# A change to a kernel

A Trainium2 kernel in Tile. Each change is traced through the code before it is run; then its result is given, and at the end why.

## The inputs

From the reference program:

~~~python
D_MODEL = 1024
BATCH = 1
SEQ = 512
DEPTH = 1
ATTN_HEADS = 8
ATTN_HD = 64
ATTN_WIDTH = ATTN_HEADS * ATTN_HD
DILATED_PATTERNS = ((128, 1), (512, 4), (2048, 16))
ATTN_BLOCK = 128
DN_HEADS = 4
DN_KD = 128
DN_VD = 128
DN_QK_WIDTH = DN_HEADS * DN_KD
DN_V_WIDTH = DN_HEADS * DN_VD
DN_CONV_DIM = 2 * DN_QK_WIDTH + DN_V_WIDTH
CONV_K = 4
DN_CHUNK = 64
D_MIX = ATTN_WIDTH + DN_V_WIDTH
IN_SPLITS = (ATTN_WIDTH, 2 * ATTN_WIDTH, 3 * ATTN_WIDTH,
             3 * ATTN_WIDTH + DN_CONV_DIM,
             3 * ATTN_WIDTH + DN_CONV_DIM + DN_V_WIDTH,
             3 * ATTN_WIDTH + DN_CONV_DIM + DN_V_WIDTH + DN_HEADS)
IN_COLS = 3 * ATTN_WIDTH + DN_CONV_DIM + DN_V_WIDTH + 2 * DN_HEADS
N_EXPERTS = 32
TOP_K = 4
D_EXPERT = 1024
SWIGLU_LIMIT = 7.0
SWIGLU_ALPHA = 1.702
MOE_BLOCK = 128
NORM_EPS = 1e-6
kernel_name = 'hybrid_dilated_attn_gdn_moe_adaln'
_drawn_inputs = setup_inputs
def setup_inputs(seed: int = 0) -> dict:
    key = jax.random.key(seed)
    ks = jax.random.split(key, 20)
    D, L, E, F = D_MODEL, DEPTH, N_EXPERTS, D_EXPERT
    nrm = jax.random.normal
    return {
        'x': nrm(ks[0], (BATCH, SEQ, D), jnp.float32),
        'c': nrm(ks[1], (BATCH, D), jnp.float32),
        'w_ada': nrm(ks[2], (L, D, 6 * D), jnp.float32) * (0.5 * D ** -0.5),
        'b_ada': nrm(ks[3], (L, 6 * D), jnp.float32) * 0.02,
        'norm1_w': 1.0 + 0.05 * nrm(ks[4], (L, D), jnp.float32),
        'w_in': nrm(ks[5], (L, D, IN_COLS), jnp.float32) * (D ** -0.5),
        'conv_w': nrm(ks[6], (L, CONV_K, DN_CONV_DIM), jnp.float32) * 0.5,
        'A_log': jnp.log(jax.random.uniform(ks[7], (L, DN_HEADS), jnp.float32, 1.0, 16.0)),
        'dt_bias': jax.random.uniform(ks[8], (L, DN_HEADS), jnp.float32, -4.5, -2.5),
        'dn_norm_w': 1.0 + 0.05 * nrm(ks[9], (L, DN_VD), jnp.float32),
        'w_out': nrm(ks[10], (L, D_MIX, D), jnp.float32) * (D_MIX ** -0.5),
        'norm2_w': 1.0 + 0.05 * nrm(ks[11], (L, D), jnp.float32),
        'w_router': nrm(ks[12], (L, D, E), jnp.float32) * (D ** -0.5),
        'b_router': nrm(ks[13], (L, E), jnp.float32) * 0.01,
        'w1': nrm(ks[14], (L, E, D, 2 * F), jnp.float32) * (D ** -0.5),
        'b1': nrm(ks[15], (L, E, 2 * F), jnp.float32) * 0.01,
        'w2': nrm(ks[16], (L, E, F, D), jnp.float32) * (F ** -0.5),
        'b2': nrm(ks[17], (L, E, D), jnp.float32) * 0.01,
        'final_norm_w': 1.0 + 0.05 * nrm(ks[18], (D,), jnp.float32),
    }
def setup_inputs(seed=0):
    import zlib
    import numpy as np
    out = dict(_drawn_inputs(seed))
    spreads = {}
    factors = {'norm1_w': 3.339,
     'dn_norm_w': 4.469,
     'b_router': 30.47,
     'b1': 64.0,
     'b2': 64.0,
     'norm2_w': 5.017}
    for name, (base, spread) in spreads.items():
        noise = np.random.default_rng([zlib.crc32(name.encode()), seed]).standard_normal(out[name].shape)
        drawn = base * np.exp(spread * noise) if base else spread * noise
        out[name] = __import__('jax').numpy.asarray(drawn.astype(out[name].dtype))
    for name, factor in factors.items():
        out[name] = (out[name] * factor).astype(out[name].dtype)
    return out
~~~

## The kernel

This version passes the check below. Parts that the changes do not touch are left out, as marked.

~~~python
from contextlib import ExitStack, contextmanager
import math
import concourse.bass as bass
import concourse.tile as tile
from concourse import mybir
from concourse._compat import with_exitstack
F32 = mybir.dt.float32
F32R = mybir.dt.float32r
BF16 = mybir.dt.bfloat16
I32 = mybir.dt.int32
U32 = mybir.dt.uint32
AF = mybir.ActivationFunctionType
OP = mybir.AluOpType
AX = mybir.AxisListType
PSUM = bass.MemoryType.PSUM
DRAM = bass.MemoryType.DRAM
P = 128
T = 512
NTB = T // P
D = 1024
KT = D // P
NEG = -1.0e30
EPS = 1e-6
# ... lines 24 to 31 stand in the diff
for r in ROUNDS:
    COLS.append(list(range(len(RG), len(RG) + len(r))))
    RG += r
@with_exitstack
def tile_block(ctx: ExitStack, tc, x, c, w_ada, b_ada, norm1_w, w_in, conv_w, A_log, dt_bias, dn_norm_w,
               w_out, norm2_w, w_router, b_router, w1, b1, w2, b2, final_norm_w, tab, out):
    nc = tc.nc
    V, S, G, PE = nc.vector, nc.scalar, nc.gpsimd, nc.tensor
    x = x.rearrange("b t d -> (b t) d")
    out = out.rearrange("b t d -> (b t) d")
    w_ada, w_in, w_out = w_ada[0], w_in[0], w_out[0]
    const = ctx.enter_context(tc.tile_pool(name="const", bufs=1))
    dram = ctx.enter_context(tc.tile_pool(name="dram", bufs=1, space=DRAM))
    psx = ctx.enter_context(ExitStack())
    psm = psx.enter_context(tc.tile_pool(name="psm", bufs=1, space=PSUM))
# ... lines 47 to 53 left out
    ep = ex.enter_context(tc.tile_pool(name="ep", bufs=1, side="right"))
    def rawtile():
        return wp.tile([P, 2080], F32, name="raw", bufs=2)
    def bank(name, n=4):
        return psm.tile([P, n, 512 // n], F32, name=name, tag="x", bufs=6)
    flat = lambda t: t.rearrange("p a b -> p (a b)")
    def behind(i, name):
        tc.add_manual_dep(i, name, mybir.DependencyInfo(mybir.DependencyClass.NoSync, mybir.DependencyReason.DATA),
                          reason="order")
    @contextmanager
    def in_order(*engines):
        traced = nc.cur_bb.bb.instructions
        seen = {i.name for i in traced}
        yield
        kinds = {e.engine for e in engines}
        before = {}
        for i in nc.cur_bb.bb.instructions:
            if i.name in seen or i.engine not in kinds:
                continue
            if i.engine in before:
                behind(i, before[i.engine])
            before[i.engine] = i.name
    ident = const.tile([P, P], F32, name="ident")
    nc.sync.dma_start(ident, tab[:, 0:P])
    rows = ep.tile([120, P], F32, name="rows")
    S.dma_start(rows[0:8], c.rearrange("o (k p) -> (o k) p", p=P))
    S.dma_start(rows[8:56], b_ada.rearrange("o (k p) -> (o k) p", p=P))
    S.dma_start(rows[56:64], norm1_w.rearrange("o (k p) -> (o k) p", p=P))
    S.dma_start(rows[64:72], norm2_w.rearrange("o (k p) -> (o k) p", p=P))
    S.dma_start(rows[72:120], conv_w.rearrange("o j (k p) -> (o j k) p", p=P))
    xn = ep.tile([P, NTB, D], F32, name="xn")
# ... lines 85 to 88 left out
    epsc = const.tile([P, 1], F32, name="epsc")
    V.memset(epsc, EPS)
    mhalf = const.tile([P, 16], F32, name="mhalf")
    V.memset(mhalf, -0.5)
    cols = const.tile([P, 120], F32, name="cols")
    cond = const.tile([P, KT], F32, name="cond")
    S.activation(cond, mhalf[:, 0:KT], AF.Silu)
    pt = bank("cols_ps")
    PE.transpose(pt[:, 0, :120], rows, ident[:120, :120])
    V.tensor_copy(cols, pt[:, 0, :120])
    S.activation(cond, cols[:, 0:8], AF.Silu)
    hH = hp.tile([P, KT, T], F32R, name="hH")
    hL = hp.tile([P, KT, T], F32R, name="hL")
    xT = ep.tile([P, KT, T], F32, name="xT")
    st = const.tile([P, 16], F32, name="st")
    for b in range(NTB):
        S.activation(hL[:, 2 * b:2 * b + 2].rearrange("p k t -> p (k t)"), xn[:, b], AF.Square,
                     accum_out=st[:, b:b + 1])
        V.tensor_scalar(st[:, 4 + b:5 + b], st[:, b:b + 1], 1.0 / D, EPS, op0=OP.mult, op1=OP.add)
        G.tensor_tensor(st[:, 12 + b:13 + b], st[:, 4 + b:5 + b], mhalf[:, :1], op=OP.pow)
        V.tensor_scalar(xn[:, b], xn[:, b], st[:, 12 + b:13 + b], None, op0=OP.mult)
        for half in range(2):
            pt = bank("xT_ps")
            for i in range(4):
                k = half * 4 + i
                PE.transpose(pt[:, i], xn[:, b, k * P:(k + 1) * P], ident)
            S.copy(xT[:, half * 4:half * 4 + 4, b * P:(b + 1) * P], pt)
    def split(t, n, eng=V, pool=ws):
        wh = pool.tile([P, 2080], F32R, name="wH", bufs=2 if pool is ws else 1)[:, :n]
        wl = pool.tile([P, 2080], F32R, name="wL", bufs=2 if pool is ws else 1)[:, :n]
        for cs in (slice(0, n // 2), slice(n // 2, n)):
            S.copy(wh[:, cs], t[:, cs])
            eng.tensor_tensor(wl[:, cs], t[:, cs], wh[:, cs].bitcast(F32), op=OP.subtract)
# ... lines 122 to 132 left out
    first = [psm.tile([P, 512], F32, name="mm", bufs=2) for j in range(2)]
    def modulation(k0, tiles):
        pr = bank("row_ps", 1)[:, 0, 0:256]
        for kk in range(0, KT, 2):
# ... lines 137 to 140 left out
            for i in range(2):
                for q in range(4):
                    PE.matmul(pr[q * 32:q * 32 + 32], cond[:, kk + i:kk + i + 1].to_broadcast([P, 32]),
                              r[:, i, q // 2, q % 2 * 256:q % 2 * 256 + 256], start=(kk + i == 0), stop=(kk + i == KT - 1),
                              skip_group_check=True)
        row = ep.tile([P, 256], F32, name="row", bufs=2)
        S.copy(row, pr)
        pm = bank("acc_ps", 1)[:, 0, 0:8]
        for c in range(2):
            last = PE.matmul(pm[:, c:8:2], row[:, c * P:c * P + P], ident[:, 0:P:32], start=(c == 0), stop=(c == 1),
                             skip_group_check=True)
# ... lines 152 to 202 left out
    pcol, hmask = tabc[:, 160:163], tabc[:, 163:165]
# ... lines 204 to 206 left out
    iotaS = const.tile([P, P], BF16, name="iotaS")
# ... lines 208 to 221 left out
    dn = dx_.enter_context(tc.tile_pool(name="dn", bufs=1, side="right", reuse_waits="tile"))
# ... lines 223 to 230 left out
    tri, after = tabm[:, 0:P], tabm[:, P:2 * P]
# ... lines 232 to 261 left out
        S.activation(t, ps, AF.Copy, scale=w(3))
# ... lines 263 to 315 left out
        for _ in range(n):
# ... lines 317 to 323 left out
        pt = bank("tok")
# ... lines 325 to 333 left out
        pt = bank("chn")
# ... lines 335 to 338 left out
        live = []
# ... lines 340 to 347 left out
        for _ in range(3):
# ... lines 349 to 359 left out
    V.tensor_scalar(t0, t0, 1.0, None, op0=OP.add)
# ... lines 361 to 364 left out
    V.tensor_scalar(t3, t2, 1.0, None, op0=OP.add)
# ... lines 366 to 368 left out
    V.tensor_tensor(t2, t2, t3, op=OP.mult)
    V.tensor_tensor(t0, t0, t2, op=OP.subtract)
    V.scalar_tensor_tensor(t1, t1, 0.0, t0, op0=OP.max, op1=OP.add)
# ... lines 372 to 381 left out
    for ch in range(NTB):
# ... lines 383 to 396 left out
        pq = bank("pq")
# ... lines 398 to 404 left out
    pb = bank("pb")
# ... lines 406 to 434 left out
    for u in range(2):
# ... lines 436 to 446 left out
        av.append(dn.tile([P, NTB, 256], F32, name=f"av{u}"))
# ... lines 448 to 459 left out
    for _ in mods:
# ... lines 461 to 491 left out
    on = vtok
# ... lines 493 to 496 left out
    def delta():
# ... lines 498 to 524 left out
        for si in (1, 2):
# ... lines 526 to 528 left out
            for ch in range(NTB):
# ... lines 530 to 548 left out
                p2 = bank("p2")
# ... lines 550 to 565 left out
        for ch in range(NTB):
# ... lines 567 to 589 left out
            if ch:
                pq = bank("pq")
# ... lines 592 to 596 left out
            else:
                S.copy(on[:, ch], po)
# ... lines 599 to 601 left out
            for h in range(4):
                S.activation(t[:, h], o4[:, h], AF.Square, accum_out=so[:, 0, ch * 4 + h:ch * 4 + h + 1])
            V.tensor_scalar(so[:, 1, ns], so[:, 0, ns], 1.0 / P, EPS, op0=OP.mult, op1=OP.add)
            G.tensor_tensor(so[:, 2, ns], so[:, 1, ns], mhalf[:, :4], op=OP.pow)
            G.tensor_tensor(flat(o4), flat(o4), zs[:, ch, :512], op=OP.mult)
            yield
            late_.append((ch, o4, so[:, 2, ns, None].to_broadcast([P, 4, P])))
            if ch:
                finish(*late_.pop(0))
        finish(*late_.pop(0))
        for h in range(4):
            mH[4 + h], mL[4 + h] = mD[0][:, h], mD[1][:, h]
    def item(p, b, po):
# ... lines 615 to 617 left out
        for hh in range(2):
            rs = slice(64 * hh, 64 * hh + 64)
            ps = flat(bank("ps"))
            PE.matmul(ps[:, :n], aq[p][rs, b * P:b * P + P], ak[p][rs, :n], start=True, stop=True)
            pr = ap.tile([P, T], F32, name="pr", bufs=4)
            sc = ap.tile([P, 4], F32, name="sc", bufs=6)
            V.tensor_tensor_reduce(out=pr[:, :n], in0=nab[:, T - n:], in1=ps[:, :n], scale=1.0,
                                   scalar=3.0e38, op0=OP.add, op1=OP.min, accum_out=sc[:, 0:1])
            S.activation(pr[:, :n], pr[:, :n], AF.Exp, bias=sc[:, 0:1], scale=-1.0, accum_out=sc[:, 1:2])
            prs.append((pr, sc))
        yield
        for hh, (pr, sc) in enumerate(prs):
            V.reciprocal(sc[:, 2:3], sc[:, 1:2])
            if hh:
                S.mul(pr[:, :n], pr[:, :n], sc[:, 2:3])
            else:
                V.tensor_scalar(pr[:, :n], pr[:, :n], sc[:, 2:3], None, op0=OP.mult)
        yield
        pts = []
        for hh in range(2):
            pt = bank("pt")
            for i in range(b + 1):
                PE.transpose(pt[:, i], prs[hh][0][:, i * P:i * P + P], ident)
            pT = ap.tile([P, 4, P], F32, name="pT", bufs=4)
            S.copy(pT[:, :b + 1], pt[:, :b + 1])
            pts.append(pT)
# ... lines 644 to 648 left out
        if b == 0:
            mH[p] = mp.tile([P, T], F32R, name="mH", tag="h", bufs=8)
            mL[p] = mp.tile([P, T], F32R, name="mL", tag="h", bufs=8)
            S.copy(mH[p], flat(po))
            V.tensor_tensor(mL[p], flat(po), mH[p].bitcast(F32), op=OP.subtract)
    def attention():
        live = []
        for s in range(19):
            if s < 16:
                if s % 4 == 0:
                    po = bank("po")
                live.append(item(s // 4, NTB - 1 - s % 4, po))
# ... lines 661 to 664 left out
    def router():
        psb = bank("psb", 1)
        a2c = const.tile([P, KT], F32, name="a2c")
        for half in range(2):
            pt = bank("pt")
            for i in range(4):
                PE.transpose(pt[:, i], shift2[:, (half * 4 + i) * P:(half * 4 + i + 1) * P], ident)
            rT = tw("rT")
            S.copy(rT, pt)
# ... lines 674 to 678 left out
            for i in range(4):
                PE.transpose(pt[:, i], a2[:, (half * 4 + i) * P:(half * 4 + i + 1) * P], ident)
# ... lines 681 to 683 left out
        V.tensor_tensor(wr, wr, a2c[:, :, None].to_broadcast([P, KT, 32]), op=OP.mult)
    def merge(*gens):
        n = max(c for _, c in gens)
        got = [0.0] * len(gens)
        for s in range(n):
            for i, (g, c) in enumerate(gens):
                got[i] += c / n
                while got[i] >= 1.0 - 1e-9:
                    got[i] -= 1.0
                    next(g, None)
        for g, _ in gens:
            for _ in g:
                pass
    merge((delta(), 34), (attention(), 21), (router(), 2))
    apx.close()
    dx_.close()
    late = ctx.enter_context(tc.tile_pool(name="late", bufs=1, side="right", reuse_waits="tile"))
    op_ = wx.enter_context(tc.tile_pool(name="op", bufs=1, reuse_waits="tile"))
# ... lines 702 to 710 stand in the diff
        return pool.tile([P, 2048], F32, name="raw", bufs=n)
    W = {}
    def load(which, e, src, upto=8, after=None):
        ts = W.setdefault((which, e), [])
        for i in range(len(ts), min(upto, 8 if which == 1 else 4)):
            t = rawx()
            if after is not None:
                G.tensor_copy(t[0:1, 0:1], after)
            if which == 1:
                nc.sync.dma_start(t, src[i * P:(i + 1) * P, :])
            else:
                nc.sync.dma_start(t.rearrange("p (k n) -> p k n", k=2),
                                  src[2 * i * P:2 * (i + 1) * P, :].rearrange("(p k) n -> p k n", k=2))
            ts.append(t)
    x1 = [op_.tile([P, D], F32, name=f"x1_{b}") for b in range(NTB)]
    for b in range(NTB):
        nc.sync.dma_start(x1[b], x[b * P:(b + 1) * P, :])
    h2d = dram.tile([T, D], F32, name="h2d")
    yd = dram.tile([T, D], F32, name="yd")
    lg = late.tile([P, NTB, E], F32, name="lg")
    s2 = late.tile([P, NTB, 8], F32, name="s2")
    mx8 = late.tile([P, NTB, 8], F32, name="mx8")
    ix8 = late.tile([P, NTB, 8], U32, name="ix8")
    ge = late.tile([P, NTB, 4], F32, name="ge")
    ixf = late.tile([P, NTB, 4], F32, name="ixf")
    o4 = late.tile([P, 2, NTB, 4, E], F32, name="o4", tag="o4")
    oh4, og4 = o4[:, 0], o4[:, 1]
    mkb = late.tile([P, 2, NTB, E], BF16, name="mkb")
    gt = late.tile([P, 2, NTB, E], F32, name="gt")
    by_e = lambda t: t.rearrange("p k e -> p e k")
    b1s = late.tile([P, 2048], BF16, name="b1s")
    b2s = late.tile([P, 1024], F32R, name="b2s")
    for i in range(4):
        f, ns = (oh4, og4)[i % 2].rearrange("p b k e -> p (b k e)"), slice(i * 512, i * 512 + 512)
# ... lines 745 to 748 left out
        S.copy(b1s[:96, ns], f[:96])
        V.tensor_tensor(f[:96], f[:96], b1s[:96, ns], op=OP.subtract)
        q = op_.tile([P, 512], BF16, name="junk")
        S.copy(q[:96], f[:96])
        S.copy(b1s[32:64, ns], q[32:64])
        V.tensor_tensor(b1s[64:96, ns], f[64:96], q[64:96], op=OP.subtract)
    for i in range(2):
        f, ns = flat(op_.tile([P, 4, P], F32, name="hT", bufs=2)), slice(i * 512, i * 512 + 512)
# ... lines 757 to 759 left out
        S.mul(b2s[:96, ns], f[:96], ALPHA)
        V.scalar_tensor_tensor(b2s[32:64, ns], f[32:64], ALPHA, b2s[32:64, ns].bitcast(F32), op0=OP.mult, op1=OP.subtract)
    plg = psm.tile([P, NTB, E], F32, name="plg", tag="x", bufs=6)
    def proj(u, b):
        bs = slice(b * P, b * P + P)
        cs = slice(u * 256, u * 256 + 256)
# ... lines 766 to 774 left out
    def route_half(b, half, between=lambda: None):
        xh = x1[b][:, half * 512:half * 512 + 512]
        S.activation(op_.tile([P, 512], BF16, name="junk"), xh, AF.Square, accum_out=s2[:, b, half:half + 1])
        pt = bank("pt")
        for i in range(4):
            PE.transpose(pt[:, i], xh[:, i * P:(i + 1) * P], ident)
        hT = op_.tile([P, 4, P], F32, name="hT", bufs=2)
        (S.copy if half else V.tensor_copy)(hT, pt)
        between()
        for i in range(4):
            PE.matmul(plg[:, b], hT[:, i], wr[:, half * 4 + i], start=(b == 0 and half == 0 and i == 0),
                      stop=(b == NTB - 1 and half == 1 and i == 3), skip_group_check=True)
    def gates_of(b):
        V.tensor_scalar(ge[:, b], mx8[:, b, 0:4], mx8[:, b, 0:1], None, op0=OP.subtract)
        S.activation(ge[:, b], ge[:, b], AF.Exp, accum_out=s2[:, b, 2:3])
        V.reciprocal(s2[:, b, 3:4], s2[:, b, 2:3])
        V.tensor_scalar(ge[:, b], ge[:, b], s2[:, b, 3:4], 1.0 / ALPHA, op0=OP.mult, op1=OP.mult)
        V.tensor_tensor(og4[:, b], oh4[:, b], ge[:, b, :, None].to_broadcast([P, 4, E]), op=OP.mult)
        V.tensor_reduce(out=gt[:, 0, b], in_=by_e(og4[:, b]), axis=AX.X, op=OP.add)
    XA, stored = {}, []
    def scaled(b, c0, c1):
        if c0 == 0:
            XA[b] = op_.tile([P, D], F32, name="xa", bufs=4)
        G.tensor_tensor(XA[b][:, c0:c1], x1[b][:, c0:c1], a2[:, c0:c1], op=OP.mult)
    def top4(b, between=lambda: None):
        route_half(b, 1, between)
        V.tensor_tensor(s2[:, b, 4:5], s2[:, b, 0:1], s2[:, b, 1:2], op=OP.add)
        V.tensor_scalar(s2[:, b, 5:6], s2[:, b, 4:5], 1.0 / D, EPS, op0=OP.mult, op1=OP.add)
        G.tensor_tensor(s2[:, b, 6:7], s2[:, b, 5:6], mhalf[:, :1], op=OP.pow)
        scaled(b, 768, D)
# ... lines 805 to 807 left out
        V.max(out=mx8[:, b], in_=lg[:, b])
        V.max_index(out=ix8[:, b], in_max=mx8[:, b], in_values=lg[:, b])
        V.tensor_copy(ixf[:, b], ix8[:, b, 0:4])
        V.tensor_tensor(oh4[:, b], iotaE[:, None, :].to_broadcast([P, 4, E]),
                        ixf[:, b, :, None].to_broadcast([P, 4, E]), op=OP.is_equal)
        with nc.allow_low_precision(reason="zeros and ones"):
            V.tensor_reduce(out=mkb[:, 0, b], in_=by_e(oh4[:, b]), axis=AX.X, op=OP.add)
# ... lines 815 to 829 left out
        V.tensor_scalar(dst, dst, 1024.0, None, op0=OP.add)
# ... lines 831 to 836 left out
        OH[b] = op_.tile([P, P], F32, name="oh0", bufs=4)
# ... lines 838 to 890 left out
    moe = ctx.enter_context(tc.tile_pool(name="moe", bufs=1, reuse_waits="tile"))
    tabs = moe.tile([P, 64], F32, name="tabs")
    nc.sync.dma_start(tabs, tab[:, 1701:1765])
    slots, room = tabs[:, 0:E], tabs[:, E:2 * E]
# ... lines 895 to 899 left out
        for half, pt in enumerate(xacc):
            (xlast := S.copy(x0[:, half * 4:half * 4 + 4], pt))
    XT = {c: (x0, 1, o) for c, (_, o) in zip(COLS[0], ROUNDS[0])}
    psx.close()
    ps2 = ctx.enter_context(tc.tile_pool(name="ps2", bufs=1, space=PSUM, reuse_waits="tile"))
    AL = []
    def accumulator():
        AL.append(ps2.tile([P, 512], F32, name="acc", bufs=6))
        return AL[-1]
    def accumulators(rounds, bsel):
        accs = []
        for g, _ in rounds:
            ac = [accumulator() for _ in range(2 if g == 2 else 1)]
            w, r = D // g, P // g
            for j, a in enumerate(ac):
                for n in range(g):
                    b = b1s[:96].rearrange("p (a c) -> p a c", a=2)[:, j:j + 3 - len(ac), n * w:n * w + w]
                    PE.matmul(a[n * r:n * r + r].rearrange("p (a c) -> p a c", c=w), bsel(r), b, start=True, stop=False,
                              skip_group_check=True)
# ... lines 919 to 926 left out
    part = {2: hmask[:, 1:2], 4: selF[:, 32:33]}
    gate2s, iotas = {}, {}
    for g, w in ((2, 512), (4, 256)):
        r = P // g
        gate2s[g] = moe.tile([P, w], F32, name=f"gate2_{g}")
        iotas[g] = moe.tile([P, g, r], BF16, name=f"iota{g}")
        G.tensor_copy(iotas[g], iotaS[:, None, 0:r].to_broadcast([P, g, r]))
        for n in range(g):
            S.copy(gate2s[g][n * r:n * r + r], gate2[n * r:n * r + r, n * w:n * w + w])
    def positions(i):
        pp = ps2.tile([P, NTB, E], F32, name="tr", bufs=2)
# ... lines 938 to 941 left out
    def gate_parts(r, g):
        for i in range(3):
            V.tensor_copy(r[..., 3 + i], g)
            if i < 2:
                V.tensor_tensor(g, g, r[..., 3 + i], op=OP.subtract)
    def fill_lists(rounds, pos_of, rec_of, ix, go, gates=None):
        n = len(rounds)
        ohs, sl = {}, moe.tile([P, n, 6], F32, name="sl", tag="sl", bufs=2)
        for c0, c1 in ((0, 3), (3, 6)) if gates else ((0, 6),):
            if c0:
                gates()
            pl = ps2.tile([P, n, 6], F32, name="tr", bufs=2)
            for i, (g, o) in enumerate(rounds):
                if c0 == 0:
                    oh = ohs[i] = moe.tile([P, NTB, P], BF16, name="oh", bufs=4)
                    for b in range(NTB):
                        if o:
                            V.tensor_scalar(oh[:, b], flat3(iotas[g]), pos_of(i, b), float(-o), op0=OP.subtract, op1=OP.is_equal)
                        else:
                            V.tensor_scalar(oh[:, b], flat3(iotas[g]), pos_of(i, b), None, op0=OP.is_equal)
# ... lines 962 to 964 left out
            if c0 == 0:
                f = moe.tile([P, 2, n], F32, name="slf", tag="slf", bufs=2)
# ... lines 967 to 969 left out
                for i, (g, _) in enumerate(rounds):
                    V.tensor_scalar(ix[:, i:i + 1], f[:, 0, i:i + 1], float(g), part[g], op0=OP.mult, op1=OP.add)
        V.tensor_reduce(out=go, in_=sl[:, :, 3:6], axis=AX.X, op=OP.add)
    flat3 = lambda t: t.rearrange("p a b -> p (a b)")
    g0 = late.tile([P, NTB, 2], F32, name="g0")
    def first_gates():
        gates_of(NTB - 2)
        gates_of(NTB - 1)
        V.tensor_copy(g0, gt[:, 0, :, 0:2])
# ... lines 979 to 981 left out
    with in_order(V):
        fill_lists(RG[:n01], lambda i, b: pos0[:, b, of01[i]:of01[i] + 1], lambda i, b: rec0[:, b, of01[i]], idx[:, :n01],
                   gate[:, :n01], first_gates)
    rec = moe.tile([P, NTB, E, 6], BF16, name="rec")
    oe_ = moe.tile([P, 8 * E], F32, name="order").rearrange("p (i e) -> p i e", e=E)
    ev = moe.tile([P, 2, NR, E], F32, name="ev")
    NX = 4
    xg = [moe.tile([P, 512], F32, name=f"xg{i}") for i in range(NX)]
    for t in xg:
        z = S.mul(t.rearrange("p (a b) -> p a b", a=4), ident[:, None, :].to_broadcast([P, 4, P]), 0.0)
        behind(z.ins, xlast.ins.name)
    def transposed(src, name, g):
        m = 8 // g
        xs = moe.tile([P, 4, P], F32, name=name + "S", bufs=3)
        pt = ps2.tile([P, 4, P], F32, name="tr", bufs=2)
        for j in range(m):
            cs = slice(j * P, j * P + P) if name == "x" else slice(j // 2 * 256 + j % 2, j // 2 * 256 + 256, 2)
            tc.keep_in_program_order(PE.transpose(pt[:, j], src[:, cs], ident))
        S.copy(xs[:, :m], pt[:, :m])
        return xs, g, 0
    XG, UT, AT = {}, {}, {}
    def gather(key, g, ix, t):
        t = t[:, :D // g]
        G.indirect_dma_start(out=t, out_offset=None, in_=h2d.rearrange("t (h d) -> (t h) d", h=g),
                             in_offset=bass.IndirectOffsetOnAxis(ap=ix, axis=0), bounds_check=g * T - 1, oob_is_err=False)
        XG[key] = t
    def of_channels(x, k, r):
        xs, g, o = x
        m = 8 // g
        return xs[:, k, o:o + r] if g == 1 else xs[:, k % m, k // m * r:k // m * r + r]
    def up(keys, rounds, tiles, bsel):
        xs = [XT.pop(c) for c in keys]
        accs = ACC.pop() if ACC else accumulators(rounds, bsel)
        for k, t in enumerate(tiles):
            order = list(zip(rounds, xs, accs))
            for (g, _), x, ac in order[::-1] if k % 2 else order:
                w, r = D // g, P // g
                for j, a in enumerate(ac):
                    for n in range(g):
                        m = t.rearrange("p (a c) -> p a c", a=2)[:, j:j + 3 - len(ac), n * w:n * w + w]
                        PE.matmul(a[n * r:n * r + r].rearrange("p (a c) -> p a c", c=w), of_channels(x, k, r), m, start=False,
                                  stop=(k == KT - 1), skip_group_check=True)
        for key, (g, _), ac in zip(keys, rounds, accs):
            w = D // g
            gl, li = (ac[0], ac[1]) if g == 2 else (ac[0][:, :w], ac[0][:, w:])
            sg = moe.tile([P, 512], F32, name="sg", bufs=2)[:, :w]
            ut = moe.tile([P, 512], F32, name="ut", bufs=3)[:, :w]
            S.activation(sg, gl, AF.Silu, scale=ALPHA)
# ... lines 1030 to 1036 stand in the diff
            order = list(zip(rounds, as_, accs))
            for (g, _), x, ac in order[::-1] if i % 2 else order:
                w, r = D // g, P // g
                for j in range(2):
                    k = 2 * i + j
                    for n in range(g):
                        PE.matmul(ac[n * r:n * r + r, :w], of_channels(x, k, r), t[:, j * D + n * w:j * D + n * w + w],
                                  start=(k == 0), stop=(k == KT - 1), skip_group_check=True)
            if i < 3:
# ... lines 1046 to 1052 stand in the diff
            V.scalar_tensor_tensor(y, py[:, :w], go[:, q:q + 1], gate2s[g], op0=OP.mult, op1=OP.mult)
            G.indirect_dma_start(out=yd.rearrange("t (h d) -> (t h) d", h=g),
# ... lines 1055 to 1083 stand in the diff
        one = moe.tile([P, NTB, P], F32R, name="one")
# ... lines 1085 to 1138 stand in the diff
    pc = ps2.tile([P, E], F32, name="tr", bufs=2)
    for b in range(NTB):
        PE.matmul(pc, onesb, mkb[:, 0, b], start=(b == 0), stop=(b == NTB - 1))
    r, t, cw = (oe_[:, i] for i in range(3))
    cmp = moe.tile([P, E, E], F32, name="cmp", tag="big")
    row, col = lambda t: t[:, None, :].to_broadcast([P, E, E]), lambda t: t[:, :, None].to_broadcast([P, E, E])
    V.tensor_tensor(cw, pc, tieb, op=OP.add)
    V.tensor_tensor(cmp, row(cw), col(cw), op=OP.is_gt)
    V.tensor_reduce(out=t, in_=cmp, axis=AX.X, op=OP.add)
    V.tensor_tensor(cmp, row(iotaE), col(t), op=OP.is_equal)
    V.tensor_tensor(cmp, cmp, row(slots), op=OP.mult)
    V.tensor_reduce(out=r, in_=cmp, axis=AX.X, op=OP.add)
    pe = late.tile([P, 1], F32, name="pe")
    V.scalar_tensor_tensor(t, esel, 1.0, r, op0=OP.mult, op1=OP.mult, accum_out=pe)
    selq = late.tile([P, E], F32, name="selq")
    selp = late.tile([P, E], BF16, name="selp")
    V.tensor_scalar(selq, iotaE, pe, None, op0=OP.is_equal)
    V.tensor_copy(selp, selq)
    pi = ps2.tile([P, E], F32, name="tr", bufs=2)
    PE.matmul(pi, pcol[0:E, 0:1].to_broadcast([E, P]), selq[0:E], start=True, stop=True)
    ei = late.tile([P, E], I32, name="ei")
    V.tensor_copy(ei, pi)
    for i in range(NR):
        V.tensor_copy(ev[:, 0, i], pi)
        V.tensor_scalar(ev[:, 1, i], room, float(HB * i) - 4096.0, None, op0=OP.add)
# ... lines 1164 to 1167 left out
    V.tensor_tensor(og_f, oh_f, r[:, None, :].to_broadcast([P, NTB * 4, E]), op=OP.mult)
    V.tensor_reduce(out=ix_f, in_=og_f, axis=AX.X, op=OP.add)
    V.tensor_tensor(oh_f, iotaE[:, None, :].to_broadcast([P, NTB * 4, E]),
                    ix_f[:, :, None].to_broadcast([P, NTB * 4, E]), op=OP.is_equal)
    with nc.allow_low_precision(reason="zeros and ones"):
        V.tensor_reduce(out=mkb[:, 1], in_=by_be(oh4), axis=AX.X, op=OP.add)
    V.tensor_tensor(og_f, oh_f, ge.rearrange("p b k -> p (b k)")[:, :, None].to_broadcast([P, NTB * 4, E]), op=OP.mult)
    V.tensor_reduce(out=gt[:, 1], in_=by_be(og4), axis=AX.X, op=OP.add)
    posm = late.tile([P, NTB, E], F32, name="posm")
    place(posm, mkb[:, 1], positions(1))
    gate_parts(rec, gt[:, 1])
    fnw = late.tile([P, D], F32, name="fnw", tag="o4")
    G.dma_start(fnw, final_norm_w[None, :].to_broadcast([P, D]))
    def make_lists(e0, n):
        c0, c1 = COLS[e0][0], COLS[e0 + n - 1][-1] + 1
        of = [e for e in range(e0, e0 + n) for _ in COLS[e]]
        fill_lists(RG[c0:c1], lambda i, b: posm[:, b, of[i]:of[i] + 1], lambda i, b: rec[:, b, of[i]], idx[:, c0:c1], gate[:, c0:c1])
    regs = {}
    def weights(w, i):
# ... lines 1187 to 1190 left out
        return w[0, bass.ds(regs[i], 1)].rearrange("o k n -> (o k) n")
    steps = [("u", 0)]
    for i in range(1, E):
        steps += [("u", i), ("d", i - 1)]
    steps.append(("d", E - 1))
    nx = [len(COLS[1])]
    ahead, pending = 0, []
    def fetch(i):
        for c in COLS[i]:
            gather(c, RG[c][0], idx[:, c:c + 1], xg[nx[0] % NX])
            pending.insert(0, turn(XT, XG, "x", c))
            nx[0] += 1
    def turn(dst, src, name, c):
        return lambda: dst.update({c: transposed(src.pop(c), name, RG[c][0])})
    for s, (what, i) in enumerate(steps):
        while ahead < min(len(steps), s + 4):
# ... lines 1207 to 1224 stand in the diff
            pending.append(turn(AT, UT, "a", c))
        if i == 0:
            make_lists(2, 4)
            for c in COLS[1]:
                pending.insert(0, turn(XT, XG, "x", c))
        elif i + 1 < E:
            fetch(i + 1)
        if i % 4 == 2 and i + 4 < E:
            n = min(4, E - (i + 4))
            make_lists(i + 4, n)
        if i == 12:
            pc = ps2.tile([P, E], F32, name="tr", bufs=2)
            for b in range(NTB):
                PE.matmul(pc, onesb, mkb[:, 1, b], start=(b == 0), stop=(b == NTB - 1))
            fl = moe.tile([P, NR, E], F32, name="fl")
            over = moe.tile([P, E], F32, name="over")
            V.tensor_tensor(over, pc, room, op=OP.subtract)
            for z in range(NR):
                V.tensor_scalar(fl[:, z], over, float(HB * z), None, op0=OP.is_gt)
            cu = [moe.tile([P, NR * E], F32, name=f"cu{z}") for z in range(2)]
# ... lines 1245 to 1252 left out
            nov = late.tile([P, 1], I32, name="nov")
# ... lines 1254 to 1256 left out
            cj = late.tile([P, 1], F32, name="cj")
            V.memset(cj, 0.0)
    def round_of(j):
        tmp = moe.tile([P, 1024], F32, name="o_tmp", tag="big")
        eq, t, oe, tp, tr, ts, pv = (tmp[:, a:a + n] for a, n in ((0, NR * E), (NR * E, NR * E), (384, E), (416, 4 * E),
                                                                  (544, 6 * E), (736, E), (768, NTB)))
        tp, tr = (i.rearrange("p (a e) -> p a e", e=E) for i in (tp, tr))
        o = moe.tile([P, 2], F32, name="o_er")
        V.tensor_scalar(eq, flf, j, None, op0=OP.is_equal)
        for i in range(2):
            V.scalar_tensor_tensor(t, eq, 1.0, ev[:, i].rearrange("p r e -> p (r e)"), op0=OP.mult, op1=OP.mult,
                                   accum_out=o[:, i:i + 1])
        ej = moe.tile([P, 1], I32, name="o_ei")
        V.tensor_copy(ej, o[:, 0:1])
        er = nc.sync.value_load(ej[0:1, 0:1], min_val=0, max_val=E - 1)
        V.tensor_reduce(out=oe, in_=eq.rearrange("p (r e) -> p e r", r=NR), axis=AX.X, op=OP.add)
        V.tensor_tensor(tp, posm, oe[:, None, :].to_broadcast([P, NTB, E]), op=OP.mult)
        V.tensor_reduce(out=pv, in_=tp, axis=AX.X, op=OP.add)
        V.tensor_scalar(pv, pv, o[:, 1:2], 4096.0, op0=OP.subtract, op1=OP.subtract)
        rv = moe.tile([P, NTB, 6], BF16, name="o_rv")
        for b in range(NTB):
            V.tensor_tensor(tr, rec[:, b].rearrange("p e c -> p c e"), oe[:, None, :].to_broadcast([P, 6, E]), op=OP.mult)
            with nc.allow_low_precision(reason="one term of each sum is not zero, and it is a bfloat16"):
                V.tensor_reduce(out=rv[:, b], in_=tr, axis=AX.X, op=OP.add)
        sv = moe.tile([P, 1], BF16, name="o_sv")
        V.tensor_tensor(ts, selq, oe, op=OP.mult)
        with nc.allow_low_precision(reason="zeros and ones"):
            V.tensor_reduce(out=sv, in_=ts, axis=AX.X, op=OP.add)
        ix, go = moe.tile([P, 1], U32, name="o_ix"), moe.tile([P, 1], F32, name="o_go")
        fill_lists([(2, 0)], lambda i, b: pv[:, b:b + 1], lambda i, b: rv[:, b], ix, go)
        of = lambda w: w[0, bass.ds(er, 1)].rearrange("o k n -> (o k) n")
        return of(w1), of(w2), ix, go, lambda r: sv[:96].to_broadcast([96, r])
    nrounds = nc.values_load(nov[0:1, 0:1], min_val=0, max_val=63)
    with tc.For_i(0, nrounds, 1):
        s1, s2_, ix, go, sl_ = round_of(cj)
        V.tensor_scalar(cj, cj, 1.0, None, op0=OP.add)
        load(1, "o", s1)
        load(2, "o", s2_)
        gather("o", 2, ix, xg[0])
# ... lines 1296 to 1302 stand in the diff
    j = np.arange(P)[None, :]
    e = np.arange(32)[None, :]
    f = lambda a: np.broadcast_to(a, (P, a.shape[1])).astype(np.float32)
    blocks = [f(((p >> s) - 1 == (j >> s)) & ((p >> s) % 2 == 1)) for s in (5, 6)]
    dist = T - P + p - np.arange(T)[None, :]
    count = (dist >= 0) * ((dist <= 128).astype(int) + (dist % 4 == 0) + (dist % 16 == 0))
    nab = np.where(count > 0, -np.log(np.maximum(count, 1)), -NEG)
    tie = f(np.where(e < 2, -1.0e6 * (e + 1), -e / 64))
    sel = [f((p < 96) & (p % 32 == e)), f(p // 32 + 0 * e)]
    return np.ascontiguousarray(np.concatenate(
        [f(p == j), f(j >= p), f(j < p)] + blocks + [f(nab), f((j < p) * NEG), f(j > p), f(j), f(e), f(p % 32 == e), tie]
        + sel + [f(p), f(-p), f(p + T), f(p < 64), f(p >= 64), f(np.array([SLOTS])), f(np.array([ROOM]))], 1), dtype=np.float32)
_INS = ["x", "c", "w_ada", "b_ada", "norm1_w", "w_in", "conv_w", "A_log", "dt_bias", "dn_norm_w", "w_out", "norm2_w",
        "w_router", "b_router", "w1", "b1", "w2", "b2", "final_norm_w"]
def kernel(**inputs):
# ... lines 1318 to 1322 left out
    for name in _INS:
        a = np.ascontiguousarray(inputs[name])
        arrays["in_" + name] = a
        args.append(nc.dram_tensor("in_" + name, a.shape, mybir.dt.from_np(a.dtype), kind="ExternalInput").ap())
    arrays["in_tab"] = tables()
    args.append(nc.dram_tensor("in_tab", arrays["in_tab"].shape, F32, kind="ExternalInput").ap())
    args.append(nc.dram_tensor("out_0", (1, T, D), F32, kind="ExternalOutput").ap())
# ... lines 1330 to 1333 left out
~~~

## The check

Each version is built for the chip and then run in the instruction-level simulator with its race detector on. The run must end, and the outputs must be finite and agree with the reference within bounds. A version can fail by a data race, a semaphore race, a deadlock, NaN or inf, wrong values, a read of memory that it has not written, or a refusal by the build. The simulator fills memory that was never written with NaN and refuses most reads of bytes that still belong to an earlier tile. Tile gives a tile its slot at its first write; tiles of one tag take their slots in the order in which the code first writes them, while other ready work may be reordered; a deadlock over slots is found when the kernel is built. The race detector takes semaphore waits and drains, with what follows from them, as order. Queue order serves between TensorE's matmuls and transposes, except in the row-tile case below; on another engine it does not order a compute instruction's write after an earlier compute instruction's read, whatever the distance. It also counts as data races, when nothing orders them, two engines on one PSUM bank and 32-partition quadrant, reads included; two matmuls from different row tiles of one tiling mode into one bank and quadrant; and two Pool instructions in which different Q7 cores both read or both write the same 16 partitions, the cores being counted from each operand's start partition. A wait on an engine's compute instruction covers its earlier compute instructions. Most reads of SBUF or PSUM bytes last written under another tensor's name are refused, padding included.

## Change 1, to the kernel above

~~~diff
--- before.py
+++ after.py
@@ -24,8 +24,8 @@
 ALPHA = 1.702
 GATE_MAX = 7.0 * ALPHA / (1.0 + math.exp(-7.0 * ALPHA))
 Z0, DK0, DQ0, DV0 = 3072, 2048, 1536, 2560
-ROOM = [128, 128, 64, 64, 96, 64, 64, 192, 32, 96, 32, 160, 64, 64, 128, 64, 128, 64, 96, 64, 96, 64, 96, 64, 96, 64, 96, 64,
-        32, 96, 32, 64]
+ROOM = [128, 128, 64, 64, 96, 64, 64, 192, 32, 96, 32, 160, 64, 64, 128, 64, 128, 64, 96, 64, 96, 64, 96, 64, 96, 64, 96, 32,
+        96, 32, 64, 64]
 SLOTS = sorted(range(2, 32), key=lambda i: -ROOM[i]) + [0, 1]
 ROUNDS = [[(2, o) for o in range(0, r - 63, 64)] + ([(4, r - 32)] if r % 64 else []) for r in ROOM]
 COLS, RG = [], []
@@ -702,9 +702,13 @@
     E, HB, NR = 32, 64, 6
     NL, NM = 6, 7
     seq = [0]
+    LAST = []
     def rawx():
         s = seq[0] % (2 + NL + NM)
         seq[0] += 1
+        while LAST and s < NL:
+            s = seq[0] % (2 + NL + NM)
+            seq[0] += 1
         if NL <= s < NL + 2:
             return rawtile()[:, :2048]
         pool, n = (late, NL) if s < NL else (moe, NM)
@@ -1030,7 +1034,7 @@
             V.tensor_scalar(ut, li, -6.0, 8.0, op0=OP.max, op1=OP.min)
             V.scalar_tensor_tensor(ut, sg, GATE_MAX, ut, op0=OP.min, op1=OP.mult)
             UT[key] = ut
-    def down(keys, rounds, tiles, ix, go, between=lambda i: None, last=False, first=False):
+    def down(keys, rounds, tiles, ix, go, between=lambda i: None, last=None):
         as_ = [AT.pop(c) for c in keys]
         accs = [accumulator() for _ in rounds]
         for i, t in enumerate(tiles):
@@ -1046,7 +1050,7 @@
                 between(i)
         for q, ((g, _), py) in enumerate(zip(rounds, accs)):
             if last:
-                add_rows(py, go[:, q:q + 1], ix[:, q:q + 1], first)
+                last(py, go[:, q:q + 1], ix[:, q:q + 1])
                 continue
             w = D // g
             y = moe.tile([P, 512], F32, name="y", tag="y", bufs=3)[:, :w]
@@ -1055,29 +1059,99 @@
                                  out_offset=bass.IndirectOffsetOnAxis(ap=ix[:, q:q + 1], axis=0), in_=y, in_offset=None,
                                  bounds_check=g * T - 1, oob_is_err=False, compute_op=OP.add)
     RES = {}
-    def residual():
-        for name, pool in (("res", moe), ("out", late)):
-            ts = [pool.tile([P, 2048], F32, name="raw", bufs=NM if pool is moe else NL) for _ in range(2)]
+    LISTS = (E - 2, E - 1)
+    cut = [slice(n * 512, n * 512 + 512) for n in range(2)]
+    half_of = lambda t, n: t[n * HB:n * HB + HB]
+    def places():
+        for name in ("res", "out"):
+            ts = [late.tile([P, 2048], F32, name="raw", bufs=NL) for _ in range(2)]
             RES[name] = [ts[b // 2][:, b % 2 * D:b % 2 * D + D] for b in range(NTB)]
-        for b in range(NTB):
-            nc.sync.dma_start(RES["res"][b], yd[b * P:(b + 1) * P, :])
-        RES["p2"] = [accumulator() for _ in range(2)]
+        a, c = (late.tile([P, 2048], F32, name="raw", bufs=NL) for _ in range(2))
+        RES["y"] = [a[:, n * 512:n * 512 + 512] for n in range(2)]
+        g4 = a[:, 1024:1408].rearrange("p (b a e) -> p b a e", b=NTB, a=3)
+        gT = a[:96, 1408:1920]
+        RES["fn"], RES["row"] = c[:, 0:512], c[:, 512:1024]
+        oh0, oh1 = c[:, 1024:1536].rearrange("p (b r) -> p b r", b=NTB), c[:, 1536:1792].rearrange("p (b r) -> p b r", b=NTB)
+        RES["oh"] = [oh0[:, :, 0:HB], oh1]
+        RES["both"], RES["pair"], RES["fx"] = c[:, 1792:1920], c[:, 1920:2048], a[:, 1920:1936]
+        LAST.append(1)
+        for b in range(NTB):
+            G.tensor_copy(g4[:, b], gt[:, 0, b, None, :].to_broadcast([P, 3, E]))
+        pt = flat(ps2.tile([P, 4, P], F32, name="tr", bufs=2))[:96]
+        for b in range(NTB):
+            PE.transpose(pt[:, b * P:b * P + P], g4[:, b].rearrange("p a e -> p (a e)"), ident)
+        gR = gT.bitcast(F32R)
+        S.copy(gR, pt)
+        V.tensor_tensor(gR[64:], pt[64:], gT[64:], op=OP.subtract)
+        for b in range(NTB):
+            for n in range(2):
+                pn = accumulator()
+                PE.matmul(pn, gR[:, b * P:b * P + P], b2s[:96, cut[n]], start=True, stop=True)
+                S.copy(RES["out"][b][:, cut[n]], pn)
         for n in range(2):
-            bias2(RES["p2"][n], 1, n)
-    def gates_by_expert():
-        g4 = late.tile([P, 2048], F32, name="raw", bufs=NL)[:, :NTB * 3 * E].rearrange("p (b a e) -> p b a e", b=NTB, a=3)
-        for b in range(NTB):
-            G.tensor_copy(g4[:, b], gt[:, 0, b, None, :].to_broadcast([P, 3, E]))
-        gT = moe.tile([P, 2048], F32R, name="raw", bufs=NM)[:96, :T]
-        pt = flat(ps2.tile([P, 4, P], F32, name="tr", bufs=2))[:96]
-        for b in range(NTB):
-            PE.transpose(pt[:, b * P:b * P + P], g4[:, b].rearrange("p a e -> p (a e)"), ident)
-        S.copy(gT, pt)
-        V.tensor_tensor(gT[64:], pt[64:], gT[64:].bitcast(F32), op=OP.subtract)
-        RES["g"] = gT
-    def bias2(pn, b, n):
-        PE.matmul(pn, RES["g"][:, b * P:b * P + P], b2s[:96, n * 512:n * 512 + 512], start=True, stop=False)
-    def add_rows(py, gcol, ix, first):
+            G.dma_start(half_of(RES["fn"], n), final_norm_w[None, cut[n]].to_broadcast([HB, 512]))
+            V.tensor_tensor(RES["pair"][:, n * HB:n * HB + HB], ident[:, 0:HB], ident[:, HB:P], op=OP.add)
+        for i, e in enumerate(LISTS):
+            for b in range(NTB):
+                V.tensor_scalar(RES["oh"][i][:, b], iotaS[:, 0:HB], posm[:, b, e:e + 1], None, op0=OP.is_equal)
+        V.tensor_copy(oh0[:, :, HB:P], oh0[:, :, 0:HB])
+        pb = flat(ps2.tile([P, 4, P], F32, name="tr", bufs=2))[:, 0:HB]
+        for b in range(NTB):
+            PE.matmul(pb, oh0[:, b], RES["oh"][1][:, b], start=(b == 0),
+                      stop=(b == NTB - 1))
+        for n in range(2):
+            V.tensor_scalar(RES["both"][:, n * HB:n * HB + HB], pb, hmask[:, n:n + 1], None, op0=OP.mult)
+    def norm_block(b):
+        sq, ms, sc = (RES["fx"][:, 3 * b + i:3 * b + i + 1] for i in range(3))
+        S.activation(RES["out"][b], RES["res"][b], AF.Square, accum_out=sq)
+        V.tensor_scalar(ms, sq, 1.0 / D, EPS, op0=OP.mult, op1=OP.add)
+        G.tensor_tensor(sc, ms, mhalf[:, :1], op=OP.pow)
+        V.scalar_tensor_tensor(RES["out"][b], RES["res"][b], sc, fnw, op0=OP.mult, op1=OP.mult)
+        return nc.sync.dma_start(out[b * P:(b + 1) * P, :], RES["out"][b])
+    def sums():
+        for b in range(NTB):
+            G.dma_start(RES["res"][b], yd[b * P:(b + 1) * P, :])
+        RES["stores"] = []
+        for b in range(NTB):
+            V.tensor_tensor(RES["res"][b], RES["res"][b], RES["out"][b], op=OP.add)
+            RES["stores"].append(norm_block(b))
+    def of_list(i):
+        acc = accumulator()
+        for b in range(NTB):
+            for n in range(2):
+                PE.matmul(half_of(acc, n), RES["oh"][i][:, b], RES["res"][b][:, cut[n]], start=(b == 0),
+                          stop=(i == 0 and b == NTB - 1), skip_group_check=True)
+        if i:
+            PE.matmul(acc, RES["both"], RES["y"][0], start=False, stop=True, skip_group_check=True)
+        RES["acc"] = acc
+    def last_rows(i):
+        def rows(py, gcol, ix):
+            y, row = RES["y"][i], RES["row"]
+            sq, ms, sc = (RES["fx"][:, 12 + j:13 + j] for j in range(3))
+            if i == 0:
+                of_list(0)
+            V.scalar_tensor_tensor(y, py, gcol, gate2s[2], op0=OP.mult, op1=OP.mult)
+            V.tensor_tensor(row, y, RES["acc"], op=OP.add)
+            junk = moe.tile([P, 512], F32, name="sg", bufs=2)
+            S.activation(junk, row, AF.Square, accum_out=sq)
+            pq = flat(ps2.tile([P, 4, P], F32, name="tr", bufs=2))[:, 0:1]
+            PE.matmul(pq, RES["pair"], sq, start=True, stop=True)
+            V.tensor_scalar(ms, pq, 1.0 / D, EPS, op0=OP.mult, op1=OP.add)
+            G.tensor_tensor(sc, ms, mhalf[:, :1], op=OP.pow)
+            V.scalar_tensor_tensor(row, row, sc, RES["fn"], op0=OP.mult, op1=OP.mult)
+            w = G.indirect_dma_start(out=out.rearrange("t (h d) -> (t h) d", h=2),
+                                     out_offset=bass.IndirectOffsetOnAxis(ap=ix, axis=0), in_=row, in_offset=None,
+                                     bounds_check=2 * T - 1, oob_is_err=False)
+            for o in RES["stores"]:
+                tc.add_manual_dep(w.ins, o.ins.name,
+                                  mybir.DependencyInfo(mybir.DependencyClass.Sync, mybir.DependencyReason.DATA),
+                                  reason="the same rows")
+            RES["stores"] = [w]
+            RES["ix"] = RES.get("ix", []) + [ix]
+            if i == 0:
+                of_list(1)
+        return rows
+    def add_rows(y, ix):
         ixb = moe.tile([P, 1 + NTB], F32, name="ixb")
         V.tensor_copy(ixb[:, NTB:], ix)
         V.tensor_scalar(ixb[:, NTB:], ixb[:, NTB:], part[2], 0.5, op0=OP.subtract, op1=OP.mult)
@@ -1085,54 +1159,25 @@
         for b in range(NTB):
             V.tensor_scalar(ixb[:, b:b + 1], ixb[:, NTB:], float(-b * P), None, op0=OP.add)
             V.tensor_scalar(one[:, b], iotaS, ixb[:, b:b + 1], None, op0=OP.is_equal)
-        y = moe.tile([P, D], F32, name="ylast", tag="big")
         yh, yl = (moe.tile([P, 512], F32R, name=n, tag="y", bufs=3) for n in ("yh", "yl"))
-        V.scalar_tensor_tensor(y[:, :512], py, gcol, gate2s[2], op0=OP.mult, op1=OP.mult)
-        S.copy(yh, y[:, :512])
-        V.tensor_tensor(yl, y[:, :512], yh.bitcast(F32), op=OP.subtract)
-        of = lambda t, n: t[n * HB:n * HB + HB]
-        ones_of = lambda b, n: one[n * HB:n * HB + HB, b]
-        if not first:
-            RES["p2"] = [accumulator() for _ in range(3)]
-        others = [a for a in AL[-6:] if all(a is not q for q in RES["p2"][:2])]
-        acc = [[flat(ps2.tile([P, 4, P], F32, name="tr", bufs=2)) for _ in range(2)], RES["p2"][:2], others[:2], others[2:]]
-        fx = moe.tile([P, 3, 2 * NTB], F32, name="fx")
-        cut = [slice(n * 512, n * 512 + 512) for n in range(2)]
-        if first:
-            for b in (0, 2, 3):
-                for n in range(2):
-                    bias2(acc[b][n], b, n)
-        for n in range(2):
-            PE.matmul(acc[0][n], ident, RES["res"][0][:, cut[n]], start=not first, stop=False)
-        def rms(b, xs):
-            n = len(xs)
-            sq, ms, sc = (fx[:, i, 2 * b:2 * b + n] for i in range(3))
-            for i, x in enumerate(xs):
-                S.activation(y[:, :D // n], x, AF.Square, accum_out=sq[:, i:i + 1])
-                S.activation(ms[:, i:i + 1], sq[:, i:i + 1], AF.Identity, scale=1.0 / D, bias=ms[:, 0:1] if i else epsc)
-            G.tensor_tensor(sc[:, 0:1], ms[:, n - 1:n], mhalf[:, :1], op=OP.pow)
-        with in_order(PE, V, S, G):
-            for b in (1, 2, 3, 0):
-                for n in range(2):
-                    PE.matmul(acc[b][n], ones_of(b, n), of(yh, n), start=(b > 0 and not first), stop=False)
-                    PE.matmul(acc[b][n], ones_of(b, n), of(yl, n), start=False, stop=True)
-                for a in {1: (1,), 3: (2, 3)}.get(b, ()):
-                    for n in range(2):
-                        V.tensor_tensor(RES["res"][a][:, cut[n]], RES["res"][a][:, cut[n]], acc[a][n], op=OP.add)
-                if b == 1:
-                    G.tensor_tensor(RES["out"][1], RES["res"][1], fnw, op=OP.mult)
-                    rms(1, [RES["res"][1]])
-            V.tensor_scalar(RES["out"][1], RES["out"][1], fx[:, 2, 2:3], None, op0=OP.mult)
-            for b in (2, 3):
-                rms(b, [RES["res"][b]])
-                V.scalar_tensor_tensor(RES["out"][b], RES["res"][b], fx[:, 2, 2 * b:2 * b + 1], fnw, op0=OP.mult, op1=OP.mult)
-            rms(0, acc[0])
+        S.copy(yh, y)
+        V.tensor_tensor(yl, y, yh.bitcast(F32), op=OP.subtract)
+        for b in range(NTB):
             for n in range(2):
-                V.scalar_tensor_tensor(RES["out"][0][:, cut[n]], acc[0][n], fx[:, 2, 0:1], fnw[:, cut[n]], op0=OP.mult,
-                                       op1=OP.mult)
-                S.copy(RES["res"][0][:, cut[n]], acc[0][n])
-        for b in (1, 2, 3, 0):
-            nc.sync.dma_start(out[b * P:(b + 1) * P, :], RES["out"][b])
+                acc = accumulator()
+                o = half_of(one, n)[:, b]
+                PE.matmul(acc, o, half_of(yh, n), start=True, stop=False)
+                PE.matmul(acc, o, half_of(yl, n), start=False, stop=True)
+                V.tensor_tensor(RES["res"][b][:, cut[n]], RES["res"][b][:, cut[n]], acc, op=OP.add)
+    def other_rows(py, gcol, ix):
+        for y, i in zip(RES["y"], RES["ix"]):
+            add_rows(y, i)
+            V.memset(y, 0.0)
+        y = moe.tile([P, D], F32, name="ylast", tag="big")[:, :512]
+        V.scalar_tensor_tensor(y, py, gcol, gate2s[2], op0=OP.mult, op1=OP.mult)
+        add_rows(y, ix)
+        for b in range(NTB):
+            norm_block(b)
     for i, c in enumerate(COLS[1]):
         gather(c, RG[c][0], idx[:, c:c + 1], xg[i])
     init_rec(rec)
@@ -1207,18 +1252,18 @@
             w_, j = steps[ahead]
             which, w_all = (1, w1) if w_ == "u" else (2, w2)
             load(which, j, weights(w_all, j), after=None if j > 1 else idx[0:1, 0:1].bitcast(F32))
+            if (w_, j) == ("d", E - 3):
+                places()
             ahead += 1
         if what == "u" or i == E - 1:
             while pending:
                 pending.pop(0)()
         if what == "d":
-            if i == E - 2:
-                gates_by_expert()
             c0, c1 = COLS[i][0], COLS[i][-1] + 1
             down(COLS[i], ROUNDS[i], W.pop((2, i)), idx[:, c0:c1], gate[:, c0:c1], lambda _: pending and pending.pop(0)(),
-                 i == E - 1, i == E - 1)
-            if i == E - 2:
-                residual()
+                 last_rows(i - (E - 2)) if i >= E - 2 else None)
+            if i == E - 3:
+                sums()
             continue
         up(COLS[i], ROUNDS[i], W.pop((1, i)), sel_of(i))
         for c in COLS[i]:
@@ -1296,7 +1341,7 @@
         XT["o"] = transposed(XG.pop("o"), "x", 2)
         up(["o"], [(2, 0)], W.pop((1, "o")), sl_)
         AT["o"] = transposed(UT.pop("o"), "a", 2)
-        down(["o"], [(2, 0)], W.pop((2, "o")), ix, go, last=True)
+        down(["o"], [(2, 0)], W.pop((2, "o")), ix, go, last=other_rows)
 def tables():
     import numpy as np
     p = np.arange(P)[:, None]
~~~

### Trace

1. The hunks, in order.
- `ROOM`: entries 27 to 31 become 32, 96, 32, 64, 64. Experts 30 and 31 each get the single round `(2, 0)`.
- `rawx`: once `LAST` is non-empty, slots `s < NL` (pool `late`, tag `raw`, 6 bufs) are skipped.
- `down`: `last` becomes a callback.
- `places`: takes six `late` `raw` tiles (res ×2, out ×2, `a`, `c`), writes `g4`, `gT` through an F32R bitcast, the bias into `RES["out"]`, `fn`, `pair`, `oh0`, `oh1`, `both`; it uses PSUM tags `tr` (2) and `acc` (6).
- `norm_block`, `sums`: load `yd`, add the bias, normalise, store `out`.
- `of_list`, `last_rows`: one-hot gather of `res` rows into `acc`, then an indirect scatter into `out` with manual deps.
- `add_rows`, `other_rows`: overflow path inside `For_i`.
- Step loop: `places()` follows the load of `("d", 29)`; `sums()` follows `down` of expert 29.

2. `ROOM`. The multiset of sizes is unchanged, so the length of `RG` is unchanged. With r = 64, `range(0, 1, 64)` gives one round, so `last_rows` runs once per expert with q = 0, as it assumes.

3. Timing of `places`. `("u", i)` sits at index 2i−1 and `("d", i−1)` at 2i. So d29 = 60, u31 = 61, d30 = 62, d31 = 63. Index 60 is loaded when s+4 > 60, at s = 57, before `up(29)` is traced. `posm` columns 30 and 31, `gt[:, 0]` and `b2s` are written long before that.

4. Can the `late` `raw` slots deadlock? `places` asks for all six slots, and these tiles live to the end. The previous holders are weight tiles of u29 (57), d28 (58), u30 (59) and d29 (60), 24 allocations out of a cycle of 15. First writes in code order: `a` (the `g4` copy), out0, out1 (`S.copy`), `c` (the `fn` DMA), then res0 and res1 in `sums`. These wait for releases by matmuls traced later, and Tile may reorder ready work around them.
- u30's 8 tiles and d29's 4 tiles are the last 12 allocations; up to six of them are `late`.
- So `a` may wait until `up(30)` or `down(29)` has finished with a slot.

5. Do those consumers need something that `places` holds? `places` calls `accumulator()` eight times and takes `tr` twice, in code before `up(29)`. Tiles of one tag are first written in code order. So the `acc` tiles of `up(29)`, `down(28)`, `up(30)` and `down(29)` cannot get a slot until all eight `pn` tiles of `places` have had their first write. Likewise every `tr` tile traced after s = 57 waits for `pt` and `pb`.
- `pt` is first written by `PE.transpose(pt[...], g4[:, b]...)`, which needs `a` written.
- `pn` is written by a matmul that reads `gR` in `a`.
- The seventh and eighth `pn` need earlier ones released, by `S.copy(RES["out"][b]...)`. The first two are released through out0.
- `pb` needs `oh0` in `c`, the fourth new `late` tile.

6. Which slots are free without later compute? Count the `late` tiles held by unconsumed weights at s = 57. At that point u29, d28, u30 and d29 are all traced as loads and none as compute: 8 + 4 + 8 + 4 = 24 allocations against 15 slots. A window of 24 consecutive `seq` values covers a full cycle of 15 plus 9, so it holds at least six `late` tiles. All of them precede `a` in the write order of the tag `raw` in `late`.
- The last six `late` weight tiles before `a` occupy the six slots, and all six lie within these 24.
- `a` therefore needs a slot released by a matmul of `up(29)` or a later step.
- More exactly, the last six `late` allocations lie within the last 15 values: the last three tiles of d28, u30 and d29. At best the earliest is a d28 tile.

7. Can that matmul run? A d28 tile is released by `down(28)`'s `PE.matmul(ac[...], ..., t[...])`. Its `accs = [accumulator() for _ in rounds]` is traced at s = 58, after the eight `pn`. Its first write must follow theirs. The first `pn` write needs `gR`, which needs `a`, which needs a release by `down(28)` or later. That is a cycle: `a` → slot held by a d28, u30 or d29 tile → matmul into an `acc` tile traced after `places` → first write of `pn` → `a`.
- `up(30)` does not escape. `ACC.pop() if ACC else accumulators(...)` takes fresh `acc` tiles at s = 59, unless `ACC` was filled; its filling lines are left out. Its `XT` also comes from a `tr` tile traced after `pt` (`fetch(30)` runs at s = 57, after `places`), so the `tr` order blocks it regardless.
- `down(28)` takes its accumulators directly, so no unseen line opens it.

8. Does the passing code have the same pattern? The removed `gates_by_expert` ran at d30, where its `late` tile also queued behind prefetched weights. There s = 62 and the loads of u31 (at s = 58), d30 and d31 preceded it. Only d30 and d31 were unconsumed, 8 allocations. A `late` slot held by u31 or earlier was free unless all six `late` values fell within those 8, which depends on the phase of `seq`. With 8 of 15 a free slot is possible; with 24 of 15 in the new placement it is not. The count in step 6 holds for any phase, so the passing code does not contradict it.

9. The phase check: could `seq` be advanced by something other than these loads? `load` calls `rawx` once per tile, 8 for which = 1 and 4 for which = 2. For experts near 29 nothing is preloaded through `upto`. The cycle 6 + 2 + 7 = 15 matches `2 + NL + NM`. The window stands.

10. Other build risks. `gR = gT.bitcast(F32R)` is written by `S.copy` and `V.tensor_tensor` as F32R inside an F32 tile, and `gR[64:]`, `pt[64:]` and `gT[64:]` all start at partition 64. Whether the builder accepts an F32R view of an F32 tile as a matmul operand, the Trainium skill does not say; the producers do write through the F32R view. `ident[:, 0:HB]` and `ident[:, HB:P]` start in the same quadrant. `pq` with one fp32 column and `sq` as `[P, 1]` moving operand is a plain matmul. Offsets in `a`: 0–1024, 1024–1408, 1408–1920, 1920–1936; in `c` up to 2048. All are in range and disjoint.

11. Run-time places, briefly. In `of_list`, the two `start=True` matmuls write partitions 0–63 and 64–127; the Trainium skill ("PSUM — Partial Sum Buffer") states that `first_mm` clears only the written quadrants, so the groups are independent. In `add_rows` each `n` has its own `acc`, so the row tiles 0 and 64 do not share a live bank. The scatter into `out` follows the block stores by Sync deps. `both` adds list 30's `y` to tokens found in both lists, and `V.memset(y, 0.0)` makes later overflow rounds add nothing twice. None of these is reached if the build stops.

12. Weighing. The slot cycle of steps 5 to 7 follows from printed lines and the rule of first-write order per tag, for every phase of `seq` and every schedule. It is found when the kernel is built, ahead of any simulated fault. A refusal of the F32R view is possible but unsupported by a known rule. The forecast is a deadlock over `late` `raw`, `acc` and `tr` slots.

Verdict before the run: it deadlocks (chance of passing: 22 in 100).

### Result

The version deadlocked.

~~~text
DeadlockException: Deadlock detected!
Tile raw_9241 (needed by I-9242, InstDMACopy from kernel.py::724) is waiting for a slot of tag 'raw' (without tag= or offset=, a tile's tag is its name) of pool 'moe' (bufs=7); all of that tag's slots are held by raw_9037, raw_9132, raw_9134, raw_9136, raw_9235, raw_9237, raw_9239.
If the tiles on a line above must be live at the same time, raise bufs= for their tag or give some of them another tag.
  line 1375, in kernel: with tile.TileContext(nc) as tc:
~~~

## Trying a fix

Step 7 found the cycle through `up(29)`'s accumulators. Recounted, `raw_9241`, likely the fourth of u30's four `moe` tiles, needs the slot of `raw_9037`, likely u29's first, which `up(29)` frees. `places` must follow `down(29)`, but later loads must avoid `late` from d29 on.

~~~diff
--- before.py
+++ after.py
@@ -1075,5 +1075,4 @@
         RES["oh"] = [oh0[:, :, 0:HB], oh1]
         RES["both"], RES["pair"], RES["fx"] = c[:, 1792:1920], c[:, 1920:2048], a[:, 1920:1936]
-        LAST.append(1)
         for b in range(NTB):
             G.tensor_copy(g4[:, b], gt[:, 0, b, None, :].to_broadcast([P, 3, E]))
@@ -1254,5 +1253,5 @@
             load(which, j, weights(w_all, j), after=None if j > 1 else idx[0:1, 0:1].bitcast(F32))
             if (w_, j) == ("d", E - 3):
-                places()
+                LAST.append(1)
             ahead += 1
         if what == "u" or i == E - 1:
@@ -1264,4 +1263,5 @@
                  last_rows(i - (E - 2)) if i >= E - 2 else None)
             if i == E - 3:
+                places()
                 sums()
             continue
~~~

The six `late` slots then await only u30's and d29's matmuls, traced earlier with their PSUM tiles. u31, d30 and d31 use the seven `moe` and two `rawtile` slots, and their waits are on `up(30)`, `down(29)` and `up(31)`, none of which needs a later load. A second fault may have been hidden: the build never reached simulation, so the scatter into `out`, its order against the loop's stores and the row gathers are untested. That is the main risk. Chance of passing: 72 in 100.

The patched version was refused by the build.

~~~text
DOES NOT COMPILE: [INTERNAL_ERROR] [NCC_INLA001] Unhandled exception with message: === BIR verification failed ===
Reason: Instruction output is consumed by FP32r matmult I-9588 but is not rounded to FP32r
Instruction: I-9576
Opcode: TensorCopy
Instruction Source: (TensorCopy: I-9576)Source Kernel "kernel:"File "kernel.py",line 1078
Output index: 0
Argument AP:
Access Pattern: [[2048,128],[1,96]]
Offset: 1024
Memory Location: {raw_9574}@SB<0,178752>(128x8192)#Internal DebugInfo: <raw_9574||[128, 2048]>
[cut]
~~~

### A second try, on top of the first

The deadlock is gone; a fault that it hid now shows. The refusal names the matmul I-9588 as an FP32r consumer and the copy I-9576, line 1078, as a producer that is not rounded. Its output starts at offset 1024 of `raw_9574` with 96 elements on 128 partitions: this is `G.tensor_copy(g4[:, b], ...)` for b = 0. The matmul reads `gR`, elements 1408 to 1919. The column ranges are disjoint, so the verifier likely judges writers by the memory location, or by flat ranges over its 2048-element rows, which interleave. `gT = a[:96, 1408:1920]` set this off; the removed code used a separate F32R tile. The repair must give the rounded gates a tile that only F32R writes reach. Tag `y` of `moe` already holds F32R tiles of that size, `yh` and `yl`. No other printed F32R operand shares a tile with F32 writes.

~~~diff
--- before.py
+++ after.py
@@ -1070,5 +1070,4 @@
         RES["y"] = [a[:, n * 512:n * 512 + 512] for n in range(2)]
         g4 = a[:, 1024:1408].rearrange("p (b a e) -> p b a e", b=NTB, a=3)
-        gT = a[:96, 1408:1920]
         RES["fn"], RES["row"] = c[:, 0:512], c[:, 512:1024]
         oh0, oh1 = c[:, 1024:1536].rearrange("p (b r) -> p b r", b=NTB), c[:, 1536:1792].rearrange("p (b r) -> p b r", b=NTB)
@@ -1080,7 +1079,7 @@
         for b in range(NTB):
             PE.transpose(pt[:, b * P:b * P + P], g4[:, b].rearrange("p a e -> p (a e)"), ident)
-        gR = gT.bitcast(F32R)
+        gR = moe.tile([P, 512], F32R, name="gT", tag="y", bufs=3)[:96]
         S.copy(gR, pt)
-        V.tensor_tensor(gR[64:], pt[64:], gT[64:], op=OP.subtract)
+        V.tensor_tensor(gR[64:], pt[64:], gR[64:].bitcast(F32), op=OP.subtract)
         for b in range(NTB):
             for n in range(2):
~~~

Both writers of the new tile, `S.copy` and the subtraction, write F32R, as in the removed code, so the verifier has no unrounded producer. The tag keeps three slots of 512 words, so no space is added. Its slot comes from output tiles of earlier rounds and is freed by the eight bias matmuls, before `add_rows` wants any. The remaining risk is in the run: the order of the scatters into `out`, the PSUM groups in `of_list`, and the overflow loop's stores. Chance of passing: 71 in 100.

The patched version passed the check.

The last run confirms both edits: the first removed the deadlock, the second the refusal. Step 7 did not name `up(29)`'s accumulators, as the first try says: it named those of `down(28)` and `up(30)`, and step 5 lists those of `up(29)`. The second edit changes no value: the F32 copies wrote columns 1024 to 1407 of `a`, which the matmul did not read, so it only satisfies the build's verifier. Nothing ran on a chip. The patch cures both faults and keeps the change, but gives up tracing the bias sums and one-hots before `up(29)`. "`places` must follow `down(29)`" is too strong: after `up(30)`, u30's four `late` slots would likely do for `a`, `c` and `out`. The first forecast's list of waits omits `down(28)`, which frees slots for u31.

## Why change 1 failed

The check's stated rule decides: tiles of one tag are first written in code order, so work traced beside a prefetch must not need, for the first writes of its own `tr` or `acc` tiles, a slot whose consumers take `tr` or `acc` tiles traced after those.

The lines were protected before by what `gates_by_expert` took. It ran at d30, wrote a `tr` tile and no `acc` tile, and only d31's four weight tiles could wait on its `pt`, against six `late` slots.

The second fault has its own rule, given by the build's message: an instruction output that an FP32r matmul consumes has to be rounded to FP32r. Before the change, `g4` and `gT` were separate tiles, and both writers of `gT` wrote F32R. Sharing `a` let the plain F32 copy count as a producer.

On a chip. The build stops while the instructions are being ordered, so no program exists and nothing reaches a chip.

The trace in hindsight. Steps 5 to 7 decided it. The counts 57, 24 and 3 + 8 + 4 = 15 hold.

Step 8 is true in "depends on the phase of `seq`", which speaks of slots held by u31 or earlier, but its answer did not need the phase: the matmuls of `down` of expert 30 waited for no tile that `gates_by_expert` writes, so at most d31's 4 tiles could block 6 slots, in any phase.

Step 12 named `late`, `acc` and `tr`; the message names `moe` `raw`, likely a consequence of the stalled `up(29)`. Step 7 left `ACC` to left-out lines. Step 10's doubt on `gT.bitcast(F32R)` was near a real fault: it looked at the writers of `gR` and not at the F32 copy into `g4` in the same tile.

To carry over. When new work is placed beside a weight prefetch, check whether its first write needs a slot held by tiles whose consumers are traced later, and whether those consumers take PSUM tiles of a tag (`acc`, `tr`) that the new work writes first. Put an F32R matmul operand in a tile that only F32R writes reach.
